# A change to a kernel

A Trainium2 kernel in raw Bass. Each change is traced through the code before it is run; then its result is given, and at the end why.

## The inputs

From the reference program:

~~~python
D_MODEL = 1024
BATCH = 1
SEQ = 1024
DEPTH = 2
DEC_BATCH = 8
DEC_SEQ = 1
PAST_LEN = 2048
PAGE_SIZE = 128
HEAD_DIM = 64
CONV_WIDTH = 256
CONV_K = 3
MLA_HEADS = 8
Q_RANK = 256
KV_RANK = 128
QK_NOPE = 64
QK_ROPE = 32
V_DIM = 64
ROPE_THETA = 10000.0
Q_BLOCK = 128
MLSTM_HEADS = 4
MLSTM_DH = 64
MLSTM_WIDTH = MLSTM_HEADS * MLSTM_DH
MLSTM_CHUNK = 64
MIX_WIDTH = CONV_WIDTH + MLA_HEADS * V_DIM + MLSTM_WIDTH
N_MIX_HEADS = MIX_WIDTH // HEAD_DIM
N_IN = 3 * CONV_WIDTH + Q_RANK + KV_RANK + QK_ROPE + 4 * MLSTM_WIDTH + 2 * MLSTM_HEADS
N_GROUPS = 4
EXPERTS_PER_GROUP = 8
N_EXPERTS = N_GROUPS * EXPERTS_PER_GROUP
TOP_K = 2
D_EXPERT = 256
MOE_BLOCK = 128
D_PLE = 256
DN_ALPHA = (2 * DEPTH) ** 0.25
DN_BETA = (8 * DEPTH) ** -0.25
LN_EPS = 1e-5
RMS_EPS = 1e-6
kernel_name = "hymba_conv_mla_mlstm_hmoe_step"
~~~

The reference program's inputs, by name, type and shape:

~~~text
x_prompt: float32 [1, 1024, 1024]
x_sample: float32 [8, 1, 1024]
cache_ckv: float32 [2, 160, 128, 128]
cache_krope: float32 [2, 160, 128, 32]
state_conv: float32 [2, 8, 2, 256]
state_mlstm_C: float32 [2, 8, 4, 64, 64]
state_mlstm_n: float32 [2, 8, 4, 64]
state_mlstm_m: float32 [2, 8, 4]
page_table: int32 [8, 16]
p_prompt: float32 [2, 1, 1024, 256]
p_sample: float32 [2, 8, 1, 256]
ln0_g: float32 [1024]
ln0_b: float32 [1024]
w_in: float32 [2, 1024, 2216]
conv_w: float32 [2, 3, 256]
q_norm_g: float32 [2, 256]
w_uq: float32 [2, 256, 768]
kv_norm_g: float32 [2, 128]
w_ukv: float32 [2, 128, 1024]
mlstm_gate_b: float32 [2, 8]
mix_norm_g: float32 [2, 1024]
w_out: float32 [2, 1024, 1024]
ln1_g: float32 [2, 1024]
ln1_b: float32 [2, 1024]
w_group: float32 [2, 1024, 4]
b_group: float32 [2, 4]
w_expert: float32 [2, 1024, 32]
b_expert: float32 [2, 32]
e_gate: float32 [2, 32, 1024, 256]
e_up: float32 [2, 32, 1024, 256]
e_down: float32 [2, 32, 256, 1024]
w_pe: float32 [2, 256, 1024]
w_pg: float32 [2, 1024, 1024]
ln2_g: float32 [2, 1024]
ln2_b: float32 [2, 1024]
~~~

## The kernel

This version passes the check below. Parts that the changes do not touch are left out, as marked.

~~~python
from contextlib import ExitStack, nullcontext
import concourse.bass as bass
from concourse import mybir
F32 = mybir.dt.float32
I32 = mybir.dt.int32
ALU = mybir.AluOpType
ACT = mybir.ActivationFunctionType
AX = mybir.AxisListType
ds = bass.ds
P = 128
D = 1024
KC = D // P
SEQ, DECB, PAST = 1024, 8, 2048
DEPTH = 2
TP = SEQ // P
NT = TP + 1
# ... lines 17 to 19 left out
CONVW, QR, KVR, ROPE, NOPE, VD = 256, 256, 128, 32, 64, 64
H, QK = 8, 96
HALF = ROPE // 2
# ... lines 23 to 31 left out
LN_EPS, RMS_EPS = 1e-5, 1e-6
SCALE = float(QK) ** -0.5
# ... lines 34 to 36 left out
XROWS = 2 * (SEQ + DECB) + P
def tile_turns(eng, tiles=NT):
    with eng.Fori(0, tiles // 2) as r:
# ... lines 40 to 43 left out
class Steps:
    def __init__(self, eng, sem, turn, steps):
        self.eng, self.sem, self.base, self.steps, self.n = eng, sem, turn * steps, steps, 0
    def did(self, ins):
        self.n += 1
        ins.then_inc(self.sem, 1)
    def wait(self):
        self.eng.wait_ge(self.sem, self.base + self.n)
# ... lines 52 to 69 stand in the diff
        return [self.sem(f"{name}{i}") for i in range(2)]
    def __exit__(self, *exc):
        if exc[0] is None and self.sems:
            nums = sorted(self.sems)
            firsts = [n for n in nums if n - 1 not in nums]
            for lo in firsts:
                hi = lo
                while hi + 1 in nums:
                    hi += 1
                self.nc.all_engine_barrier(sems_to_clear=range(lo, hi + 1))
        return self.ctx.__exit__(*exc)
def rows(t, n=P):
    return ds(t * P, n)
def of_layer(ap, layer):
    inner = "abcd"[:len(ap.shape) - 1]
    return ap[ds(layer, 1)].rearrange(f"l {' '.join(inner)} -> (l {inner[0]}) {' '.join(inner[1:])}")
def row_of_layer(ap, layer):
    return ap[ds(layer, 1), :].broadcast_to([P, ap.shape[1]])
def layer_norm_steps(dve, st, x, stats, mv, rstd_in, hold):
    st.did(dve.bn_stats(stats[:, 0, :], x[:, 0:512]))
    st.did(dve.bn_stats(stats[:, 1, :], x[:, 512:1024]))
    st.wait()
    dve.memset(hold, 0.0)
    st.did(dve.bn_aggr(mv, stats[:, :, :]))
    st.wait()
    st.did(dve.tensor_scalar(rstd_in, mv[:, 1:2], LN_EPS, None, ALU.add))
LX = KVR
class PagedCache:
# ... lines 98 to 105 left out
    def load(self, eng, d, layer, first, count, phase):
        n_phys = d["cache_ckv"].shape[1]
        with eng.Fori(0, count) as p:
# ... lines 109 to 115 left out
R_SLOTS = 3
# ... lines 117 to 121 left out
def stream_and_project(nc, d, layer, ident):
    w_tok, row = d["sb_weight"], d["sb_row"]
    entry = layer is None
    following = 0 if entry else (layer + 1) % DEPTH
    assert NT % R_SLOTS == 0
    with Phase(nc) as ph:
        name = "en" if entry else "co"
# ... lines 129 to 131 left out
        g = ph.sb(f"{name}_g", [P, D])
        b = ph.sb(f"{name}_b", [P, D])
        base = ph.sb(f"{name}_base", [P, R_SLOTS, D])
        o = ph.sb(f"{name}_o", [P, R_SLOTS, D])
        stats = ph.sb(f"{name}_stats", [P, 2, 6])
        mv = ph.sb(f"{name}_mv", [P, 2, 2])
        ve = ph.sb(f"{name}_ve", [P, 2])
        sd = ph.sb(f"{name}_sd", [P, 2])
        rs = ph.sb(f"{name}_rs", [P, 2])
        shift = ph.sb(f"{name}_shift", [P, 2])
        hold = ph.sb(f"{name}_hold", [1, 1])
        if entry:
            zero = ph.sb("en_zero", [P, N_IN])
            zero_stored = d["sw"]["zero_stored"]
        else:
            r1 = ph.sb("co_r1", [P, R_SLOTS, D])
            r2 = ph.sb("co_r2", [P, R_SLOTS, D])
            gathered = [d["sw"][f"gathered{i}"] for i in range(R_SLOTS)]
        tp = [ph.ps(f"{name}_tp{i}", [P, 4, P]) for i in range(2)]
        zp = [ph.ps(f"{name}_zp{i}", [P, 512]) for i in range(NZ)]
        gains, z_stored = ph.sem("gains"), ph.sem2("z_stored")
        loaded, stored = ([ph.sem(f"{n}{i}") for i in range(R_SLOTS)] for n in ("loaded", "stored"))
        w_loaded = [ph.sem(f"w_loaded{n}") for n in range(NZ)]
        free, var_ready, sqrt_done, a_steps, b_steps, o_ready, zeroed, scale_ready, gained = (
# ... lines 156 to 162 stand in the diff
                def load(t):
                    if t >= R_SLOTS:
                        sp.wait_ge(free, t - R_SLOTS + 1)
                    sp.dma_start(base[:, t % R_SLOTS, :], d["x_all" if entry else "BASE"][rows(t)]).then_inc(loaded[t % R_SLOTS], 16)
                def load_w(n):
# ... lines 168 to 170 left out
                for buf, which in ((g, "g"), (b, "b")):
                    src = d[f"ln0_{which}"].partition_broadcast(P) if entry else row_of_layer(d[f"ln2_{which}"], layer)
                    sp.dma_start(buf[:, :], src).then_inc(gains, 16)
# ... lines 174 to 199 left out
            @block.gpsimd
            def _(pool):
                if entry:
                    pool.memset(zero[:, :], 0.0).then_inc(zeroed, 1)
                    pool.wait_ge(zeroed, 1)
                    pool.dma_start(d["Z"][0:PAD], zero[0:PAD, :]).then_inc(zero_stored, 16)
                    pool.dma_start(d["XR"][XROWS - P:XROWS], zero[:, 0:D]).then_inc(zero_stored, 16)
                    pool.dma_start(d["YR"][XROWS - P:XROWS], zero[:, 0:D]).then_inc(zero_stored, 16)
                    pool.dma_start(d["Y"][SEQ:ROWS], zero[:, 0:D]).then_inc(zero_stored, 16)
# ... lines 209 to 211 left out
                def gather(t):
# ... lines 213 to 215 left out
                    if t == TP:
                        pool.memset(r1[:, s, :], 0.0).then_inc(zeroed, 1)
                        pool.memset(r2[:, s, :], 0.0).then_inc(zeroed, 1)
                        pool.wait_ge(zeroed, 2)
                    for k, r in ((0, r1), (1, r2)):
                        pool.indirect_dma_start(r[0:m, s, :], None, d["YR"], bass.IndirectOffsetOnAxis(ap=row[0:m, k, t:t + 1], axis=0),
                                                bounds_check=XROWS - P - 1, oob_is_err=True).then_inc(gathered[s], 16)
# ... lines 223 to 225 left out
            def _(pe):
                def transposes(t):
                    pe.wait_ge(o_ready, t + 1)
                    if t >= 1:
                        pe.wait_ge(xT_ready, 2 * t)
                    for c in range(KC):
                        last = pe.transpose(tp[c // 4][:, c % 4, :], o[:, t % R_SLOTS, c::KC], ident[:, :])
                        if c % 4 == 3:
                            last.then_inc(tp_done, 1)
# ... lines 235 to 261 left out
            def _(act):
                def root(t):
                    if t < NT:
                        act.wait_ge(var_ready, t + 1)
                        act.activation(sd[:, t % 2:t % 2 + 1], ve[:, t % 2:t % 2 + 1], ACT.Sqrt).then_inc(sqrt_done, 1)
                def normalise(t):
                    if t < NT:
                        s, k = t % R_SLOTS, t % 2
                        act.wait_ge(scale_ready, t + 1)
                        if t >= R_SLOTS:
                            act.wait_ge(stored[s], 16 * (t // R_SLOTS))
                        act.activation(o[:, s, :], base[:, s, :], ACT.Identity, bias=shift[:, k:k + 1], scale=rs[:, k:k + 1]).then_inc(free, 1)
                def store(t):
                    if t < NT:
                        act.wait_ge(o_ready, t + 1)
                        act.dma_start(d["y_all"][rows(t)], o[:, t % R_SLOTS, :]).then_inc(stored[t % R_SLOTS], 16)
                def copy_transposes(t):
                    for n in range(2):
                        act.wait_ge(tp_done, 2 * t + n + 1)
                        act.activation(xT[:, t % 2, 4 * n:4 * n + 4, :], tp[n][:, :, :], ACT.Copy).then_inc(xT_ready, 1)
# ... lines 282 to 308 left out
            def _(dve):
                def sum_and_variance(t):
                    s, r = t % R_SLOTS, t // R_SLOTS
                    st = Steps(dve, a_steps, t, 4 if entry else 6)
                    dve.wait_ge(loaded[s], 16 * (r + 1))
                    acc = base[:, s, :]
                    if not entry:
                        dve.wait_ge(gathered[s], 32 * (NT // R_SLOTS) * layer + 32 * (r + 1))
                        for k, rk in ((0, r1), (1, r2)):
                            st.did(dve.scalar_tensor_tensor(acc, rk[:, s, :], w_tok[:, k, t:t + 1], acc, ALU.mult, ALU.add))
                            st.wait()
                    layer_norm_steps(dve, st, acc, stats, mv[:, t % 2, :], ve[:, t % 2:t % 2 + 1], hold[:, :])
                    st.wait()
                    dve.sem_inc(var_ready, 1)
                    st.end()
                def scale(t):
                    k = t % 2
                    st = Steps(dve, b_steps, t, 1)
                    dve.wait_ge(sqrt_done, t + 1)
                    st.did(dve.reciprocal(rs[:, k:k + 1], sd[:, k:k + 1]))
                    st.wait()
                    dve.scalar_tensor_tensor(shift[:, k:k + 1], mv[:, k, 0:1], -1.0, rs[:, k:k + 1], ALU.mult, ALU.mult).then_inc(scale_ready, 1)
                    st.end()
                def gain(t):
                    s = t % R_SLOTS
                    dve.wait_ge(free, t + 1)
                    if t == 0:
                        dve.wait_ge(gains, 32)
                    dve.tensor_tensor(o[:, s, :], o[:, s, :], g[:, :], ALU.mult).then_inc(gained, 1)
                    dve.wait_ge(gained, t + 1)
                    dve.tensor_tensor(o[:, s, :], o[:, s, :], b[:, :], ALU.add).then_inc(o_ready, 1)
# ... lines 340 to 355 left out
def mla_prepare(nc, d, layer, ident, cache):
    with Phase(nc) as ph:
# ... lines 358 to 368 left out
        sd = ph.sb("mp_sd", [P, 2])
        rs = ph.sb("mp_rs", [P, 2])
# ... lines 371 to 380 left out
        tp = ph.ps("mp_tp", [P, 4, P])
# ... lines 382 to 388 left out
        w_split, lat_ready, tp_done = ph.sem("w_split"), ph.sem("lat_ready"), ph.sem("tp_done")
# ... lines 390 to 393 left out
        with nc.Block() as block:
            @block.sync
            def _(sp):
                sp.dma_start(zq[:, 0, :], d["Z"][PAD:PAD + P, C_Q:C_Q + MLA_COLS]).then_inc(z_first, 16)
                sp.dma_start(gq[:, :], row_of_layer(d["q_norm_g"], layer)).then_inc(g_loaded, 16)
                sp.dma_start(gkv[:, :], row_of_layer(d["kv_norm_g"], layer)).then_inc(g_loaded, 16)
                sp.dma_start(trig[:, :, :], d["c_trig"].rearrange("(t p) n -> p t n", p=P)).then_inc(g_loaded, 16)
                sp.dma_start(wuq[:, :, :], of_layer(d["w_uq"], layer).rearrange("(k p) n -> p k n", k=2)).then_inc(w_loaded, 16)
                sp.dma_start(wukv[:, :, :].rearrange("p h n -> p (h n)"), of_layer(d["w_ukv"], layer)).then_inc(w_loaded, 16)
                sp.dma_start(cache.table[:, :], d["page_table"]).then_inc(cache.table_loaded, 16)
                sp.dma_start(zq[:, 1:, :], d["Z"][PAD + P:PAD + ROWS, C_Q:C_Q + MLA_COLS].rearrange("(t p) n -> p t n", p=P)).then_inc(z_loaded, 16)
                sp.wait_ge(cache.table_loaded, 16)
                cache.load(sp, d, layer, 0, cache.COUNTS[0], 0)
# ... lines 407 to 409 left out
            def _(act):
# ... lines 411 to 417 left out
                def queries_out(t, s, r):
# ... lines 419 to 423 left out
                    act.dma_start(d["QT"][:, :, rows(t)].rearrange("h p n -> p h n"), qT[:, s]).then_inc(q_stored[s], 16)
                def turn(t, s, r, first, last_tile):
# ... lines 426 to 429 left out
                    for n in range(2):
                        act.wait_ge(q_done, 2 * t + n + 1)
                        act.activation(q[:, 4 * n:4 * n + 4, :], qp[n][:, :, :], ACT.Copy).then_inc(q_copied, 1)
                    act.wait_ge(kv_done, 2 * t + 2)
                    act.wait_ge(kv_stored[s], 16 * (3 * r + 1))
                    act.activation(v[:, s, :], vp[:, :], ACT.Copy).then_inc(v_ready, 1)
                    act.wait_ge(kT_ready, 3 * t + 4)
                    act.dma_start(d["KT"][:, :, rows(t)].rearrange("h p n -> p h n"), kT[:, s]).then_inc(kv_stored[s], 16)
                    act.wait_ge(v_ready, t + 2)
                    act.dma_start(d["V"][rows(t)], v[:, s, :]).then_inc(kv_stored[s], 16)
                    act.dma_start(of_layer(d["ckv_all"], layer)[rows(t)], ckvn[:, s, :]).then_inc(kv_stored[s], 16)
                    act.dma_start(of_layer(d["krope_all"], layer)[rows(t)], kpad[:, s, NOPE:]).then_inc(c_stored[s], 16)
# ... lines 442 to 448 left out
                act.activation(wuk[:, :, :], wukv[:, :, 0:NOPE], ACT.Copy).then_inc(w_split, 1)
                act.activation(wuv[:, :, :], wukv[:, :, NOPE:], ACT.Copy).then_inc(w_split, 1)
# ... lines 451 to 458 left out
            def _(dve):
# ... lines 460 to 484 left out
                def turn(t, s, r, first, last_tile):
                    st = Steps(dve, r_steps, t, ROTATE_STEPS)
                    dve.wait_ge(tp_done, t + 1)
                    dve.tensor_copy(cT[:, s, :, :], tp[:, 0:3, :]).then_inc(cT_ready, 1)
# ... lines 489 to 518 left out
            @block.tensor
            def _(pe):
# ... lines 521 to 526 left out
                def turn(t, s, r, first, last_tile):
                    pe.wait_ge(lat_ready, t + 1)
                    for c in range(2):
                        pe.transpose(tp[:, c, :], cqn[:, c * P:(c + 1) * P], ident[:, :])
                    pe.transpose(tp[:, 2, :], ckvn[:, s, :], ident[:, :])
                    pe.transpose(tp[0:QK, 3, :], kpad[:, s, :], ident[:, :]).then_inc(tp_done, 1)
# ... lines 533 to 548 left out
                skewed_turns(pe, turn)
                queries(NT - 1)
PAIRS = H // 2
AT_ORDER = [(7, 0), (6, 1), (5, 2), (4, 3)]
AT_AHEAD = 3
# ... lines 554 to 571 stand in the diff
    order = {n: i for i, n in enumerate(n for n in range(len(units)) if finished(n))}
    with Phase(nc) as ph:
        qT = ph.sb("at_qT", [QK, 2, 2, SEQ])
        kT = ph.sb("at_kT", [QK, 2, 2, SEQ])
        v = ph.sb("at_v", [P, 2, TP, 2 * VD])
        mask = ph.sb("at_mask", [P, P])
        wide = [[ph.sb(f"at_{name}{s}{size}", [P, 4 * (2 - size), P]) for s in range(2)] for name in ("p", "pT") for size in range(2)]
        probs, pT = wide[0:2], wide[2:4]
        mx = ph.sb("at_mx", [P, 4])
        nmx = ph.sb("at_nmx", [P, 4])
        total = ph.sb("at_total", [P, 4])
        inv = ph.sb("at_inv", [P, 2, 2, 2])
        oT = ph.sb("at_oT", [P, 2, P])
# ... lines 585 to 595 stand in the diff
        cwr = ph.sb("cv_wr", [P, 3, CONVW])
        cch = ph.sb("cv_cch", [P, 3, 2 * CONVW])
        cb = ph.sb("cv_b", [P, CONVW])
        u = ph.sb("cv_u", [P, 3, CONVW])
        yc = ph.sb("cv_y", [P, CONVW])
# ... lines 601 to 603 left out
        with nc.Block() as block:
            @block.sync
            def _(sp):
                sp.dma_start(mask[:, :], d["c_causal"]).then_inc(mask_loaded, 16)
                for j in range(PAIRS):
                    if j >= 2:
                        sp.wait_ge(o_done, 8 * (j - 1))
                    sp.dma_start(qT[:, j % 2], d["QT"][2 * j:2 * j + 2, :, 0:SEQ].rearrange("h p n -> p h n")).then_inc(loaded[j % 2], 16)
                    sp.dma_start(kT[:, j % 2], d["KT"][2 * j:2 * j + 2, :, 0:SEQ].rearrange("h p n -> p h n")).then_inc(loaded[j % 2], 16)
                    sp.dma_start(v[:, j % 2], d["V"][0:SEQ, 2 * j * VD:(2 * j + 2) * VD].rearrange("(b p) n -> p b n", p=P)).then_inc(loaded[j % 2], 16)
                    if j:
                        cache.load(sp, d, layer, cache.COUNTS[0] + 14 * (j - 1), 14 if j < PAIRS - 1 else 28, 1)
            @block.tensor
            def _(pe):
                def scores(n):
                    j, s, qb = units[n]
                    pe.wait_ge(loaded[j % 2], 48 * (j // 2 + 1))
                    before = n - (2 if small(n) else 4)
                    if before >= 0:
                        pe.wait_ge(p_ready, before + 1)
                    keys = (qb + 1) * P
                    for c in range(0, keys, 512):
                        last = pe.matmul(scores_of(n)[:, c:min(c + 512, keys)], qT[:, j % 2, s, qb * P:(qb + 1) * P],
                                         kT[:, j % 2, s, c:min(c + 512, keys)], start=True, stop=True)
                    last.then_inc(s_done, 1)
                def transposes(n):
                    pe.wait_ge(p_ready, n + 1)
                    for e, k, blocks in turned.of_unit[n]:
                        if k:
                            pe.wait_ge(copied[e], k)
                        for kb in blocks:
                            last = pe.transpose(tp[e][:, kb % 4, :], probs[small(n)][units[n][1]][:, kb, :], ident[:, :])
                        last.then_inc(tp_done[e], 1)
                def weighted(n):
                    j, _, qb = units[n]
# ... lines 639 to 668 stand in the diff
                dve.wait_ge(mask_loaded, 16)
                def maximum(n):
                    qb, k = units[n][2], n % 4
                    out = scores_of(n)
                    dve.wait_ge(s_done, n + 1)
                    diag = out[:, qb * P:(qb + 1) * P]
                    st.did(dve.tensor_tensor(diag, diag, mask[:, :], ALU.add))
                    st.wait()
                    st.did(dve.tensor_reduce(mx[:, k:k + 1], out[:, 0:(qb + 1) * P], AX.X, ALU.max))
                    st.wait()
                    dve.tensor_scalar(nmx[:, k:k + 1], mx[:, k:k + 1], -SCALE, None, ALU.mult).then_inc(mx_ready, 1)
                def copies(n):
                    for e, k, blocks in turned.of_unit[n]:
                        if e == 0:
                            dve.wait_ge(tp_done[0], k + 1)
                            dve.tensor_copy(pT[small(n)][units[n][1]][:, blocks[0]:blocks[-1] + 1, :],
                                            tp[0][:, blocks[0] % 4:blocks[-1] % 4 + 1, :]).then_inc(copied[0], 1)
                def normalised(n):
# ... lines 687 to 695 stand in the diff
                    if n < len(units):
                        copies(n)
# ... lines 698 to 707 stand in the diff
                    _, s, qb = units[n]
                    k = n % 4
                    act.wait_ge(mx_ready, n + 1)
                    act.activation(probs[small(n)][s][:, 0:qb + 1, :].rearrange("p b n -> p (b n)"), scores_of(n)[:, 0:(qb + 1) * P], ACT.Exp,
                                   bias=nmx[:, k:k + 1], scale=SCALE, accum_out=total[:, k:k + 1]).then_inc(p_ready, 1)
                def copies(n):
                    for e, k, blocks in turned.of_unit[n]:
                        if e == 1:
                            act.wait_ge(tp_done[1], k + 1)
                            act.activation(pT[small(n)][units[n][1]][:, blocks[0]:blocks[-1] + 1, :],
# ... lines 718 to 726 stand in the diff
                    exponentials(n)
# ... lines 728 to 737 stand in the diff
                for s in range(2):
                    act.wait_ge(y_stored[s], 16 * PAIRS // 2)
            @block.gpsimd
            def _(pool):
                IN_ALL = 64 * TP + 48
                pool.dma_start(cwr[:, :, :].rearrange("p k n -> p (k n)"),
                               d["conv_w"].rearrange("l k n -> l (k n)")[ds(layer, 1), :].broadcast_to([P, 3 * CONVW])).then_inc(cv_w, 16)
# ... lines 745 to 755 left out
                with pool.Fori(0, TP) as t:
# ... lines 757 to 766 left out
                    pool.dma_start(d["Y"][rows(t), 0:CONVW], yc[:, :]).then_inc(cv_out, 16)
# ... lines 768 to 778 left out
                st.base = 9 * TP
# ... lines 780 to 789 left out
def mlstm_prompt(nc, d, layer, ident, cache, sample):
    with Phase(nc) as ph:
# ... lines 792 to 836 left out
        v_steps, x_free, scaled, tp_done = ph.sem("v_steps"), ph.sem("x_free"), ph.sem("scaled"), ph.sem("tp_done")
        qT_ready, kT_ready, a_done, e_ready = ph.sem("qT_ready"), ph.sem("kT_ready"), ph.sem("a_done"), ph.sem("e_ready")
        d_ready, s_ready, n_done, u_done = ph.sem("d_ready"), ph.sem("s_ready"), ph.sem("n_done"), ph.sem("u_done")
        st_ready, den_ready, y_ready, so_ready = ph.sem("st_ready"), ph.sem("den_ready"), ph.sem("y_ready"), ph.sem("so_ready")
# ... lines 841 to 848 left out
        with nc.Block() as block:
            @block.sync
            def _(sp):
                sp.dma_start(gz[:, :, :], d["Z"][PAD:PAD + SEQ, C_MI:C_MI + 2 * NH].rearrange("(c p) n -> p c n", p=P)).then_inc(loaded0, 16)
                sp.dma_start(gbias[:, :], row_of_layer(d["mlstm_gate_b"], layer)).then_inc(loaded0, 16)
# ... lines 854 to 870 left out
            def _(pool):
                sample.clear(pool)
            @block.tensor
            def _(pe):
# ... lines 875 to 927 left out
            def _(dve):
# ... lines 929 to 982 left out
                def scale(v, t, s, r):
                    wi, ws = (cols[:, k, ds(t, 1), :].rearrange("p c h -> p (c h)") for k in (1, 2))
                    xq, xk, xv = (x[:, s, i * MW:(i + 1) * MW].rearrange("p (h n) -> p h n", h=NH) for i in range(3))
                    dve.wait_ge(x_loaded[s], 16 * (r + 1))
                    dve.wait_ge(n_done, t + 1)
                    v.did(dve.tensor_scalar(ks[:, s], xk, DH ** -0.5, None, ALU.mult))
                    v.did(dve.tensor_tensor(qs[:, s], xq, wi.unsqueeze(2).broadcast_to([P, NH, DH]), ALU.mult))
                    v.did(dve.tensor_copy(vx[:, s, :, 0:DH], xv))
                    v.wait()
                    v.did(dve.tensor_tensor(vw[:, s], vx[:, s], ws.unsqueeze(2).broadcast_to([P, NH, VX]), ALU.mult))
                    v.wait()
                    dve.sem_inc(scaled, 1)
# ... lines 995 to 1043 left out
            def _(act):
# ... lines 1045 to 1090 left out
        self.loaded = ph.sem("step_loaded")
# ... lines 1092 to 1114 left out
R_PT = R_WPE + 2 * ROW_B
# ... lines 1116 to 1151 left out
class SampleInputs:
# ... lines 1153 to 1161 left out
        self.loaded = ph.sem("sa_loaded")
        self.cleared = ph.sem("sa_cleared")
    def clear(self, pool):
        pool.memset(self.cn[:, :], 0.0).then_inc(self.cleared, 1)
        pool.memset(self.own[:, :, :], 0.0).then_inc(self.cleared, 1)
        pool.memset(self.qlat[:, :, :], 0.0).then_inc(self.cleared, 1)
        pool.memset(self.qrd[:, :, :, :], 0.0).then_inc(self.cleared, 1)
        pool.memset(self.krnT[:, :], 0.0).then_inc(self.cleared, 1)
# ... lines 1170 to 1182 left out
def sample_attention(nc, d, layer, ident, cache, step, sample, out):
# ... lines 1184 to 1187 left out
    NCH = PAGES + 1
    place = {r: n for n, r in enumerate(SA_ROUNDS)}
    with Phase(nc) as ph:
        S = ph.sb("sa_S", [P, 2, SK])
# ... lines 1192 to 1196 left out
        pT = ph.sb("sa_pT", [P, NCH, P])
# ... lines 1198 to 1201 left out
        inv = ph.sb("sa_inv", [P, 2])
# ... lines 1203 to 1209 left out
        prep, q_ready, tp_done, out_dve, out_act = (ph.sem(n) for n in ("prep", "q_ready", "tp_done", "out_dve", "out_act"))
        sc_done, S_ready, steps, mx_ready, p_ready = (ph.sem(n) for n in ("sc_done", "S_ready", "steps", "mx_ready", "p_ready"))
        o_done, on_ready, oT_done, ol_ready = (ph.sem(n) for n in ("o_done", "on_ready", "oT_done", "ol_ready"))
# ... lines 1213 to 1215 left out
        with nc.Block() as block:
            @block.sync
            def _(sp):
                step.load(sp, d, layer)
                out.load_first(sp, d, layer)
                sp.wait_ge(att_ready, 1)
                sp.dma_start(d["Y"][SEQ:SEQ + DECB, CONVW:CONVW + H * VD], att[:, :]).then_inc(out_done, 16)
                sp.wait_ge(out_done, 16)
            @block.gpsimd
            def _(pool):
                pool.memset(S[:, :, PAST + DECB:], 0.0).then_inc(S_padded, 1)
            @block.tensor
            def _(pe):
                def turned(r):
# ... lines 1230 to 1251 left out
                def scores(i):
                    g, n = divmod(i, 4)
                    r = place["T", i]
                    pe.wait_ge(out_dve, 3 * r + 3)
                    pe.wait_ge(out_act, 2 * r + 2)
                    if i >= 2:
                        pe.wait_ge(S_ready, i - 1)
                    out = scp[i % 2]
                    for j in range(4):
                        pe.matmul(out[32 * j:32 * j + 32, :], qlat[:, 4 * g + j, :], cT[:, i % 2, j].rearrange("p c n -> p (c n)"),
                                  start=True, stop=False, skip_group_check=True)
                    for c in range(4):
                        for j in range(4):
                            last = pe.matmul(out[32 * j:32 * j + 32, c * P:(c + 1) * P], qrd[:, 4 * g + j, c, :], krT[:, i % 2, j, :],
                                             start=False, stop=True, skip_group_check=True)
                    last.then_inc(sc_done, 1)
# ... lines 1268 to 1321 left out
            def _(dve):
                st = Steps(dve, steps, 0, 0)
                def copied(r):
# ... lines 1325 to 1340 left out
                def maximum(i):
                    g, n = divmod(i, 4)
                    dve.wait_ge(S_ready, i + 1)
                    st.did(dve.tensor_reduce(mxp[:, g, n:n + 1], S[:, g, n * 512:(n + 1) * 512], AX.X, ALU.max))
                    if n == 3:
                        st.wait()
                        st.did(dve.tensor_reduce(mx[:, g:g + 1], mxp[:, g, :], AX.X, ALU.max))
                        st.wait()
                        dve.tensor_scalar(nmx[:, g:g + 1], mx[:, g:g + 1], -SCALE, None, ALU.mult).then_inc(mx_ready, 1)
                def normalised(g):
                    dve.wait_ge(p_ready, g + 1)
                    st.did(dve.reciprocal(inv[:, g:g + 1], total[:, g:g + 1]))
                    st.wait()
                    dve.wait_ge(o_done, g + 1)
                    dve.tensor_scalar(on[:, g, :], misc[:, 0:KVR], inv[:, g:g + 1], None, ALU.mult).then_inc(on_ready, 1)
# ... lines 1356 to 1411 left out
                def exponentials(g):
                    act.wait_ge(mx_ready, g + 1)
                    act.activation(S[:, g, 0:PAST + DECB], S[:, g, 0:PAST + DECB], ACT.Exp, bias=nmx[:, g:g + 1], scale=SCALE,
                                   accum_out=total[:, g:g + 1]).then_inc(p_ready, 1)
# ... lines 1416 to 1432 left out
        self.nc, self.base = nc, base
    def at(self, name, offset, shape, dt=F32):
        return self.nc.alloc_sbuf_tensor_at(name, shape, dt, offset=self.base + offset)
SLOTS = 4
# ... lines 1437 to 1454 left out
def mix_route_experts(nc, d, layer, ident, step, out):
    w_tok, dx = d["sb_weight"], d["sb_row"]
    wout, mixg, y, g1, y_loaded = out.wout, out.mixg, out.y, out.g1, out.y_loaded
    place = out.place
    with Phase(nc) as ph:
# ... lines 1460 to 1462 left out
        sd = ph.sb("op_sd", [P, 16])
# ... lines 1464 to 1466 left out
        stats = ph.sb("op_stats", [P, 2, 6])
        mv = ph.sb("op_mv", [P, 2])
# ... lines 1469 to 1473 left out
        before = ph.sb("ro_before", [P, P])
        ones = ph.sb("ro_ones", [P, P])
        part = ph.sb("ro_part", [P, 1])
# ... lines 1477 to 1514 left out
        pT = place.at("op_pT", R_PT, [P, 2, 2, P])
# ... lines 1516 to 1534 left out
        bank = [ph.ps(f"op_bank{i}", [P, 512]) for i in range(8)]
# ... lines 1536 to 1547 left out
        y_ready, ty_done, ty_dve, ty_act, o_done = (ph.sem(n) for n in ("y_ready", "ty_done", "ty_dve", "ty_act", "o_done"))
        x_ready, var_ready, xd_done, h1_ready = (ph.sem(n) for n in ("x_ready", "var_ready", "xd_done", "h1_ready"))
# ... lines 1550 to 1555 left out
        loaded = [ph.sem(f"loaded{i}") for i in range(SLOTS)]
        stored = ph.sem2("stored")
        slot_free, tp_done, xT_dve, gu_done = (ph.sem(n) for n in ("slot_free", "tp_done", "xT_dve", "gu_done"))
# ... lines 1559 to 1565 left out
        with nc.Block() as block:
            @block.sync
            def _(sp):
# ... lines 1569 to 1618 left out
                for b in range(1, SLOTS):
                    row = row_of(b)
# ... lines 1621 to 1626 left out
                with sp.Fori(1, -(-BLOCKS // SLOTS)) as r:
                    for s in range(SLOTS):
                        b = SLOTS * r + s
                        with sp.If(b < used):
                            e, row = expert_of(b), row_of(b)
# ... lines 1632 to 1635 left out
            def _(pool):
                pool.wait_ge(dx_ready, 1)
                for t in range(NT):
                    m = P if t < TP else DECB
                    for k in range(2):
                        pool.indirect_dma_start(d["XR"], bass.IndirectOffsetOnAxis(ap=dx[0:m, k, t:t + 1], axis=0),
                                                h1[0:m, t, :], None, bounds_check=XROWS - P - 1, oob_is_err=True).then_inc(scattered, 16)
            @block.tensor
            def _(pe):
                def y_turned(t):
# ... lines 1646 to 1792 left out
            def _(act):
# ... lines 1794 to 1875 left out
                def turn(now, before, after):
# ... lines 1877 to 1880 left out
                    if before:
                        b0, s0, r0 = before
                        k = SLOTS // 2 * r0 + s0 // 2
                        row = act.value_load(tab[0:1, ds(4 * b0 + 1, 1)], min_val=0, max_val=XROWS - P)
# ... lines 1885 to 1894 left out
            def _(dve):
# ... lines 1896 to 2104 left out
                do(TT(rank[:, :, :], rank[:, :, :], start[:, :].unsqueeze(1).broadcast_to([P, NT, NE]), ALU.add))
# ... lines 2106 to 2110 left out
                do(TS(tx[:, :], bincl[:, :], part[:, 0:1], None, ALU.is_le))
# ... lines 2112 to 2116 left out
                do(dve.scalar_tensor_tensor(tabf[:, 1:2], part[:, :], float(P), tabf[:, 1:2], ALU.mult, ALU.add))
# ... lines 2118 to 2127 left out
                def rows_turned(b, s, r):
                    for n in range(2):
                        dve.wait_ge(tp_done, 2 * b + n + 1)
                        dve.tensor_copy(xT[:, s % 2, 4 * n:4 * n + 4, :], tpe[n]).then_inc(xT_dve, 1)
                def turn(now, before, after):
# ... lines 2133 to 2138 left out
                    if before:
                        b0, s0, r0 = before
                        dve.wait_ge(stored[s0 % 2], 16 * (SLOTS // 2 * r0 + s0 // 2 + 1))
                        dve.wait_ge(y_done, b0 + 1)
                        dve.tensor_copy(ye[:, s0 % 2, 0:512], yp[0][:, :]).then_inc(y_dve, 1)
                        dve.wait_ge(slot_free, b0 + SLOTS + 1)
                        dve.tensor_copy(ye[:, s0 % 2, 512:], yp[1][:, :]).then_inc(y_dve, 1)
                    if now:
                        dve.wait_ge(ht_done, b + 1)
# ... lines 2148 to 2154 stand in the diff
        d[name] = nc.dram_tensor(f"scratch_{name}", shape, F32, kind="Internal").ap()
    with ExitStack() as ctx:
        ident = ctx.enter_context(nc.sbuf_tensor("ident", [P, P], F32))
        d["sb_weight"] = ctx.enter_context(nc.sbuf_tensor("route_weight", [P, 2, NT], F32))
        d["sb_row"] = ctx.enter_context(nc.sbuf_tensor("route_row", [P, 2, NT], mybir.dt.uint32))
        d["sw"] = {n: ctx.enter_context(nc.semaphore(f"sw_{n}")) for n in
                   ("zero_stored", "cv_w", "cv_in", "cv_out", "cv_state", "scattered", "gathered0", "gathered1", "gathered2")}
        with Phase(nc) as ph:
            got = ph.sem("ident_loaded")
            with nc.Block() as block:
                @block.sync
                def _(sp):
# ... lines 2167 to 2173 stand in the diff
                with Phase(nc) as prompt:
                    cache = PagedCache(prompt)
                    sample = SampleInputs(prompt)
                    mla_prepare(nc, d, layer, ident, cache)
                    attention(nc, d, layer, ident, cache)
# ... lines 2179 to 2185 stand in the diff
    inv = (np.float32(10000.0) ** (-np.arange(HALF, dtype=np.float32) / np.float32(HALF))).astype(np.float32)
    pos = np.concatenate([np.arange(SEQ), np.full(P, PAST)]).astype(np.float32)
    ang = (pos[:, None] * inv).astype(np.float32)
    q, k = np.arange(P)[:, None], np.arange(P)[None, :]
# ... lines 2190 to 2202 left out
OUTS = [("y_all", (ROWS, D)), ("ckv_all", (DEPTH, ROWS, KVR)), ("krope_all", (DEPTH, ROWS, ROPE)),
# ... lines 2204 to 2206 left out
PLAIN = ["cache_ckv", "cache_krope", "state_conv", "state_mlstm_C", "state_mlstm_n", "state_mlstm_m", "page_table",
         "ln0_g", "ln0_b", "w_in", "conv_w", "q_norm_g", "w_uq", "kv_norm_g", "w_ukv", "mlstm_gate_b", "mix_norm_g",
         "w_out", "ln1_g", "ln1_b", "e_gate", "e_up", "e_down", "w_pe", "w_pg", "ln2_g", "ln2_b"]
def laid_out(inputs):
# ... lines 2211 to 2214 left out
    a["x_all"] = np.concatenate([xp, xs, np.zeros((rest, D), np.float32)], 0)
    pp, ps = np.asarray(inputs["p_prompt"])[:, 0], np.asarray(inputs["p_sample"])[:, :, 0]
    a["p_all"] = np.concatenate([pp, ps, np.zeros((DEPTH, rest, DPLE), np.float32)], 1)
# ... lines 2218 to 2229 left out
    for n, shape in OUTS:
# ... lines 2231 to 2240 left out
~~~

## The check

Each version is built for the chip and then run in the instruction-level simulator with its race detector on. The run must end, and the outputs must be finite and agree with the reference within bounds. A version can fail by a data race, a semaphore race, a deadlock, NaN or inf, wrong values, a read of memory that it has not written, or a refusal by the build. The simulator fills memory that was never written with NaN and refuses most reads of bytes that still belong to an earlier tile. The race detector takes semaphore waits and drains, with what follows from them, as order. Queue order serves between TensorE's matmuls and transposes, except in the row-tile case below; on another engine it does not order a compute instruction's write after an earlier compute instruction's read, whatever the distance. It also counts as data races, when nothing orders them, two engines on one PSUM bank and 32-partition quadrant, reads included; two matmuls from different row tiles of one tiling mode into one bank and quadrant; and two Pool instructions in which different Q7 cores both read or both write the same 16 partitions, the cores being counted from each operand's start partition. A wait on an engine's compute instruction covers its earlier compute instructions. Most reads of SBUF or PSUM bytes last written under another tensor's name are refused, padding included.

## Change 1, to the kernel above

~~~diff
--- before.py
+++ after.py
@@ -52,18 +52,22 @@
     def end(self):
         assert self.n == self.steps, (self.n, self.steps)
 class Phase:
+    made = {}
     def __init__(self, nc):
         self.nc, self.sems = nc, []
     def __enter__(self):
         self.ctx = ExitStack()
         self.ctx.__enter__()
         return self
+    def fresh(self, name):
+        self.made[name] = self.made.get(name, 0) + 1
+        return name if self.made[name] == 1 else f"{name}_{self.made[name]}"
     def sb(self, name, shape, dt=F32):
-        return self.ctx.enter_context(self.nc.sbuf_tensor(name, shape, dt))
+        return self.ctx.enter_context(self.nc.sbuf_tensor(self.fresh(name), shape, dt))
     def ps(self, name, shape, dt=F32):
-        return self.ctx.enter_context(self.nc.psum_tensor(name, shape, dt))
+        return self.ctx.enter_context(self.nc.psum_tensor(self.fresh(name), shape, dt))
     def sem(self, name):
-        s = self.ctx.enter_context(self.nc.semaphore(name))
+        s = self.ctx.enter_context(self.nc.semaphore(self.fresh(name)))
         self.sems.append(s.num)
         return s
     def sem2(self, name):
@@ -156,7 +160,7 @@
             ph.sem(n) for n in ("free", "var_ready", "sqrt_done", "a_steps", "b_steps", "o_ready", "zeroed", "scale_ready", "gained"))
         tp_done, xT_ready, z_done, z_ready, z_ended = (ph.sem(n) for n in ("tp_done", "xT_ready", "z_done", "z_ready", "z_ended"))
         def projecting(eng):
-            return nullcontext() if entry else eng.If(layer + 1 < LAYERS)
+            return nullcontext()
         with nc.Block() as block:
             @block.sync
             def _(sp):
@@ -554,18 +558,13 @@
 AT_UNITS = [(j, s, qb) for j in range(PAIRS) for turn in AT_ORDER for s in range(2) for qb in turn]
 class TurnedGroups:
     def __init__(self):
-        self.of_unit, self.of_output = {}, {}
+        self.of_unit = {}
         count = [0, 0]
-        for n in range(len(AT_UNITS) + 2):
-            if n < len(AT_UNITS):
-                _, s, qb = AT_UNITS[n]
-                parts = [(1, range(0, 4)), (0, range(4, qb + 1))] if qb >= 4 else [(1 - s, range(0, qb + 1))]
-                self.of_unit[n] = [(e, count[e] + (0 if k == 0 or parts[0][0] != e else 1), blocks) for k, (e, blocks) in enumerate(parts)]
-                for e, _ in parts:
-                    count[e] += 1
-            if n >= 2 and AT_UNITS[n - 2][1] == 1:
-                self.of_output[n - 2] = count[0]
-                count[0] += 1
+        for n, (_, s, qb) in enumerate(AT_UNITS):
+            parts = [(1, range(0, 4)), (0, range(4, qb + 1))] if qb >= 4 else [(1 - s, range(0, qb + 1))]
+            self.of_unit[n] = [(e, count[e], blocks) for e, blocks in parts]
+            for e, _ in parts:
+                count[e] += 1
 def attention(nc, d, layer, ident, cache):
     units, turned = AT_UNITS, TurnedGroups()
     finished = lambda n: 0 <= n < len(units) and units[n][1] == 1
@@ -585,11 +584,11 @@
         y = ph.sb("at_y", [P, 2, TP, 2 * VD])
         sc = [ph.ps(f"at_s{i}", [P, SEQ]) for i in range(2)] + [ph.ps("at_s2", [P, 512])]
         tp = [ph.ps(f"at_tp{i}", [P, 4, P]) for i in range(2)]
-        op = ph.ps("at_o", [P, P])
+        op = ph.ps("at_o", [P, 4, P])
         mask_loaded, loaded, y_stored = ph.sem("mask_loaded"), ph.sem2("loaded"), ph.sem2("y_stored")
         s_done, steps, mx_ready, p_ready = ph.sem("s_done"), ph.sem("steps"), ph.sem("mx_ready"), ph.sem("p_ready")
         tp_done, copied = ph.sem2("tp_done"), ph.sem2("copied")
-        o_done, oT_ready = ph.sem("o_done"), ph.sem("oT_ready")
+        o_done, oT_ready, y_turned, y_ready = ph.sem("o_done"), ph.sem("oT_ready"), ph.sem("y_turned"), ph.sem("y_ready")
         scores_of = lambda n: sc[2] if units[n][2] < 4 else sc[units[n][1]]
         small = lambda n: int(units[n][2] < 4)
         cw = ph.sb("cv_w", [P, CONVW, 3])
@@ -639,30 +638,30 @@
                     for m in (n - 2, n):
                         for e, k, _ in turned.of_unit[m]:
                             pe.wait_ge(copied[e], k + 1)
-                    if order[n]:
-                        pe.wait_ge(oT_ready, order[n])
+                    if order[n] >= 2:
+                        pe.wait_ge(oT_ready, order[n] - 1)
                     for kb in range(qb + 1):
                         for g in range(4):
                             part = slice(32 * g, 32 * g + 32)
-                            last = pe.matmul(op[part, :], v[:, j % 2, kb, part], pT[small(n)][g // 2][:, kb, :],
+                            last = pe.matmul(op[part, order[n] % 2, :], v[:, j % 2, kb, part], pT[small(n)][g // 2][:, kb, :],
                                              start=(kb == 0), stop=(kb == qb), skip_group_check=True)
                     last.then_inc(o_done, 1)
                 def output_turned(n):
-                    k = turned.of_output[n]
                     pe.wait_ge(oT_ready, order[n] + 1)
-                    pe.wait_ge(copied[0], k)
-                    pe.transpose(tp[0][:, 0, :], oT[:, order[n] % 2, :], ident[:, :]).then_inc(tp_done[0], 1)
+                    if order[n] >= 2:
+                        pe.wait_ge(y_ready, order[n] - 1)
+                    pe.transpose(op[:, 2 + order[n] % 2, :], oT[:, order[n] % 2, :], ident[:, :]).then_inc(y_turned, 1)
                 for n in range(AT_AHEAD):
                     scores(n)
                 for n in range(len(units) + 2):
                     if n < len(units):
                         transposes(n)
+                    if n + AT_AHEAD < len(units):
+                        scores(n + AT_AHEAD)
                     if finished(n - 1):
                         weighted(n - 1)
                     if finished(n - 2):
                         output_turned(n - 2)
-                    if n + AT_AHEAD < len(units):
-                        scores(n + AT_AHEAD)
             @block.vector
             def _(dve):
                 st = Steps(dve, steps, 0, 0)
@@ -687,9 +686,9 @@
                     j, _, qb = units[n]
                     if qb == AT_ORDER[0][0] and j >= 2:
                         dve.wait_ge(y_stored[j % 2], 16 * (j // 2))
-                    dve.wait_ge(tp_done[0], turned.of_output[n] + 1)
-                    dve.tensor_tensor(y[:, j % 2, qb, :].rearrange("p (s n) -> p s n", s=2), tp[0][:, 0, :].rearrange("p (s n) -> p s n", s=2),
-                                      inv[:, n // 4 % 2, small(n), :].unsqueeze(2).broadcast_to([P, 2, VD]), ALU.mult).then_inc(copied[0], 1)
+                    dve.wait_ge(y_turned, order[n] + 1)
+                    dve.tensor_tensor(y[:, j % 2, qb, :].rearrange("p (s n) -> p s n", s=2), op[:, 2 + order[n] % 2, :].rearrange("p (s n) -> p s n", s=2),
+                                      inv[:, n // 4 % 2, small(n), :].unsqueeze(2).broadcast_to([P, 2, VD]), ALU.mult).then_inc(y_ready, 1)
                 for n in range(AT_AHEAD):
                     maximum(n)
                 for n in range(len(units) + 2):
@@ -698,10 +697,10 @@
                         dve.wait_ge(p_ready, n + 1)
                         st.did(dve.reciprocal(inv[:, n // 4 % 2, small(n), units[n][1]:units[n][1] + 1], total[:, n % 4:n % 4 + 1]))
                         st.wait()
+                    if n + AT_AHEAD < len(units):
+                        maximum(n + AT_AHEAD)
                     if finished(n - 2):
                         normalised(n - 2)
-                    if n + AT_AHEAD < len(units):
-                        maximum(n + AT_AHEAD)
             @block.scalar
             def _(act):
                 def exponentials(n):
@@ -718,9 +717,11 @@
                                            tp[1][:, blocks[0] % 4:blocks[-1] % 4 + 1, :], ACT.Copy).then_inc(copied[1], 1)
                 def output_out(n):
                     act.wait_ge(o_done, order[n] + 1)
-                    act.activation(oT[:, order[n] % 2, :], op[:, :], ACT.Copy).then_inc(oT_ready, 1)
+                    if order[n] >= 2:
+                        act.wait_ge(y_turned, order[n] - 1)
+                    act.activation(oT[:, order[n] % 2, :], op[:, order[n] % 2, :], ACT.Copy).then_inc(oT_ready, 1)
                 def pair_stored(j):
-                    act.wait_ge(copied[0], turned.of_output[16 * j + 15] + 1)
+                    act.wait_ge(y_ready, 8 * (j + 1))
                     act.dma_start(d["Y"][0:SEQ, CONVW + 2 * j * VD:CONVW + (2 * j + 2) * VD].rearrange("(b p) n -> p b n", p=P),
                                   y[:, j % 2]).then_inc(y_stored[j % 2], 16)
                 for n in range(AT_AHEAD):
@@ -728,10 +729,10 @@
                 for n in range(len(units) + 2):
                     if n < len(units):
                         copies(n)
+                    if n + AT_AHEAD < len(units):
+                        exponentials(n + AT_AHEAD)
                     if finished(n - 1):
                         output_out(n - 1)
-                    if n + AT_AHEAD < len(units):
-                        exponentials(n + AT_AHEAD)
                     if n % 16 == 2 and n > 2:
                         pair_stored(n // 16 - 1)
                 pair_stored(PAIRS - 1)
@@ -2148,7 +2149,114 @@
                         dve.tensor_copy(heT[:, s % 2, :, :], htp[s % 2]).then_inc(hT_ready, 1)
                 rows_turned(0, 0, 0)
                 overlapped_turns(dve, used, turn)
+def combine_last(nc, d, layer, ident):
+    w_tok, row = d["sb_weight"], d["sb_row"]
+    with Phase(nc) as ph:
+        g = ph.sb("fi_g", [P, D])
+        b = ph.sb("fi_b", [P, D])
+        base = ph.sb("fi_base", [P, NT, D])
+        r1 = ph.sb("fi_r1", [P, NT, D])
+        r2 = ph.sb("fi_r2", [P, NT, D])
+        o = ph.sb("fi_o", [P, 4, D])
+        diag = ph.sb("fi_diag", [P, 2, NT, P])
+        stats = ph.sb("fi_stats", [P, 2, 2, 6])
+        mv = ph.sb("fi_mv", [P, 2, 2])
+        ve = ph.sb("fi_ve", [P, 2])
+        sd = ph.sb("fi_sd", [P, 2])
+        rs = ph.sb("fi_rs", [P, 2])
+        shift = ph.sb("fi_shift", [P, 2])
+        acc = [ph.ps(f"fi_acc{i}", [P, D]) for i in range(4)]
+        gains = ph.sem("gains")
+        loaded, gathered = ([ph.sem(f"{n}{t}") for t in range(NT)] for n in ("loaded", "rows_in"))
+        stored = [ph.sem(f"stored{i}") for i in range(4)]
+        zeroed, diag_ready, summed, stat_steps = (ph.sem(n) for n in ("zeroed", "diag_ready", "summed", "stat_steps"))
+        var_ready, sqrt_done, rs_ready, scale_ready, scaled, gained, o_ready = (
+            ph.sem(n) for n in ("var_ready", "sqrt_done", "rs_ready", "scale_ready", "scaled", "gained", "o_ready"))
+        with nc.Block() as block:
+            @block.sync
+            def _(sp):
+                for t in range(NT):
+                    sp.dma_start(base[:, t, :], d["BASE"][rows(t)]).then_inc(loaded[t], 16)
+                    if t == 0:
+                        for buf, which in ((g, "ln2_g"), (b, "ln2_b")):
+                            sp.dma_start(buf[:, :], row_of_layer(d[which], layer)).then_inc(gains, 16)
+                for t in range(NT):
+                    sp.wait_ge(o_ready, t + 1)
+                    sp.dma_start(d["y_all"][rows(t)], o[:, t % 4, :]).then_inc(stored[t % 4], 16)
+                for s in range(4):
+                    sp.wait_ge(stored[s], 16 * len(range(s, NT, 4)))
+            @block.gpsimd
+            def _(pool):
+                for t in range(NT):
+                    m = P if t < TP else DECB
+                    if t == TP:
+                        pool.wait_ge(zeroed, 2)
+                    for k, r in ((0, r1), (1, r2)):
+                        pool.indirect_dma_start(r[0:m, t, :], None, d["YR"], bass.IndirectOffsetOnAxis(ap=row[0:m, k, t:t + 1], axis=0),
+                                                bounds_check=XROWS - P - 1, oob_is_err=True).then_inc(gathered[t], 16)
+            @block.tensor
+            def _(pe):
+                pe.wait_ge(diag_ready, 2 * NT)
+                for t in range(NT):
+                    pe.wait_ge(loaded[t], 16)
+                    if t >= 4:
+                        pe.wait_ge(scaled, t - 3)
+                    for n in range(2):
+                        pe.matmul(acc[t % 4][:, n * 512:(n + 1) * 512], ident[:, :], base[:, t, n * 512:(n + 1) * 512], start=True, stop=False)
+                    pe.wait_ge(gathered[t], 32)
+                    for n in range(2):
+                        for k, r in ((0, r1), (1, r2)):
+                            last = pe.matmul(acc[t % 4][:, n * 512:(n + 1) * 512], diag[:, k, t, :], r[:, t, n * 512:(n + 1) * 512],
+                                             start=False, stop=(k == 1))
+                        last.then_inc(summed, 1)
+            @block.vector
+            def _(dve):
+                dve.memset(r1[:, TP, :], 0.0).then_inc(zeroed, 1)
+                dve.memset(r2[:, TP, :], 0.0).then_inc(zeroed, 1)
+                def sum_and_variance(t):
+                    k = t % 2
+                    for n in range(2):
+                        dve.wait_ge(summed, 2 * t + n + 1)
+                        dve.bn_stats(stats[:, k, n, :], acc[t % 4][:, n * 512:(n + 1) * 512]).then_inc(stat_steps, 1)
+                    dve.wait_ge(stat_steps, 3 * t + 2)
+                    dve.bn_aggr(mv[:, k, :], stats[:, k, :, :]).then_inc(stat_steps, 1)
+                    dve.wait_ge(stat_steps, 3 * t + 3)
+                    dve.tensor_scalar(ve[:, k:k + 1], mv[:, k, 1:2], LN_EPS, None, ALU.add).then_inc(var_ready, 1)
+                def scale(t):
+                    k = t % 2
+                    dve.wait_ge(sqrt_done, t + 1)
+                    dve.reciprocal(rs[:, k:k + 1], sd[:, k:k + 1]).then_inc(rs_ready, 1)
+                    dve.wait_ge(rs_ready, t + 1)
+                    dve.scalar_tensor_tensor(shift[:, k:k + 1], mv[:, k, 0:1], -1.0, rs[:, k:k + 1], ALU.mult, ALU.mult).then_inc(scale_ready, 1)
+                def gain(t):
+                    s = t % 4
+                    dve.wait_ge(scaled, t + 1)
+                    if t == 0:
+                        dve.wait_ge(gains, 32)
+                    dve.tensor_tensor(o[:, s, :], o[:, s, :], g[:, :], ALU.mult).then_inc(gained, 1)
+                    dve.wait_ge(gained, t + 1)
+                    dve.tensor_tensor(o[:, s, :], o[:, s, :], b[:, :], ALU.add).then_inc(o_ready, 1)
+                for t in range(NT):
+                    sum_and_variance(t)
+                    if t:
+                        gain(t - 1)
+                    scale(t)
+                gain(NT - 1)
+            @block.scalar
+            def _(act):
+                for t in range(NT):
+                    for k in range(2):
+                        act.activation(diag[:, k, t, :], ident[:, :], ACT.Copy, scale=w_tok[:, k, t:t + 1]).then_inc(diag_ready, 1)
+                for t in range(NT):
+                    k = t % 2
+                    act.wait_ge(var_ready, t + 1)
+                    act.activation(sd[:, k:k + 1], ve[:, k:k + 1], ACT.Sqrt).then_inc(sqrt_done, 1)
+                    act.wait_ge(scale_ready, t + 1)
+                    if t >= 4:
+                        act.wait_ge(stored[t % 4], 16 * (t // 4))
+                    act.activation(o[:, t % 4, :], acc[t % 4][:, :], ACT.Identity, bias=shift[:, k:k + 1], scale=rs[:, k:k + 1]).then_inc(scaled, 1)
 def decoder_trunk(nc, d):
+    Phase.made.clear()
     for name, shape in (("Z", (PAD + ROWS, N_IN)), ("XR", (XROWS, D)), ("YR", (XROWS, D)),
                         ("Y", (ROWS, D)), ("QT", (H, QK, ROWS)), ("KT", (H, QK, ROWS)), ("V", (ROWS, H * VD)),
                         ("BASE", (ROWS, D))):
@@ -2167,7 +2275,7 @@
                     sp.dma_start(ident[:, :], d["c_ident"]).then_inc(got, 16)
                     sp.wait_ge(got, 16)
         stream_and_project(nc, d, None, ident)
-        with nc.Fori(0, LAYERS) as layer:
+        for layer in range(LAYERS):
             with Phase(nc) as samples:
                 step = StepInputs(samples)
                 out = OutputInputs(nc, samples)
@@ -2179,7 +2287,9 @@
                     mlstm_prompt(nc, d, layer, ident, cache, sample)
                     sample_attention(nc, d, layer, ident, cache, step, sample, out)
                 mix_route_experts(nc, d, layer, ident, step, out)
-            stream_and_project(nc, d, layer, ident)
+            if layer + 1 < LAYERS:
+                stream_and_project(nc, d, layer, ident)
+        combine_last(nc, d, LAYERS - 1, ident)
 LAYERS = DEPTH
 def constants():
     import numpy as np
~~~

### Trace

1. Hunks, in order.
 - `Phase`: `fresh` gives each SBUF, PSUM and semaphore name a suffix from its second use.
 - `projecting` becomes `nullcontext()`.
 - `TurnedGroups`: `of_output` is gone, so group counts cover only the probability transposes into `tp[0]`, `tp[1]`.
 - `attention`: `op` grows from `[P, P]` to `[P, 4, P]`, and semaphores `y_turned` and `y_ready` are added.
 - PE: `weighted` writes `op[part, order[n] % 2, :]` with a looser `oT_ready` wait; `output_turned` writes `op[:, 2 + order[n] % 2, :]`; `scores(n + AT_AHEAD)` moves up.
 - DVE: `normalised` reads `op` and increments `y_ready`; `maximum` moves up.
 - ACT: `output_out` reads `op[:, order[n] % 2, :]` and waits on `y_turned`; `pair_stored` waits on `y_ready`; `exponentials` moves up.
 - `combine_last` is new, with `fi_` buffers, four two-bank `acc` tensors and its own semaphores.
 - `decoder_trunk`: a Python layer loop, with `combine_last` after the final layer.

2. Names and layer loop. `fresh` covers `sb`, `ps` and `sem`. `place.at("op_pT", ...)` goes through `alloc_sbuf_tensor_at(name, ...)` without it, so the same name is now made once per layer. Does the builder refuse that? No printed line tells, so no finding rests on it. `ds(layer, 1)` and `32 * (NT // R_SLOTS) * layer` take plain integers. The projecting call now runs only for `layer + 1 < LAYERS`, which matches the old `If`.

3. PSUM space in `attention`. `sc` holds two tensors of 1024 fp32 (2 banks each) and one of 512 (1 bank), 5 banks. `tp` takes 2. `op` is 4·128·4 = 2048 bytes, exactly 1 bank. The total is 8, so it fits. All four slots of `op` therefore lie in one bank, and every access covers all four quadrants.

4. Unit order. `AT_UNITS` starts (s0,qb7), (s0,qb0), (s1,qb7), (s1,qb0), (s0,qb6), and so on. `finished` holds for n = 2, 3, 6, 7, ..., so `order[2]=0`, `order[3]=1`, `order[6]=2`.

5. Group counts by hand. Unit 0: e1 k0, e0 k0. Unit 1: e1 k1. Unit 2: e1 k2, e0 k1. Unit 3: e0 k2. Unit 4: e1 k3, e0 k3. The waits `copied[e] >= k` before reuse and `tp_done[e] >= k+1` before copying agree with these counts, so dropping `of_output` leaves no gap in `tp`.

6. PE against ACT on the `op` bank. At PE turn n=3, `weighted(2)` writes `op[:, 0, :]` and raises `o_done` to 1. At ACT turn n=3, `output_out(2)` waits `o_done >= 1` and reads `op[:, 0, :]`. At PE turn n=4, `weighted(3)` writes `op[:, 1, :]`. What holds that write until the ACT read is done?
 The wait is `if order[n] >= 2: pe.wait_ge(oT_ready, order[n] - 1)`. With `order[3] = 1` it is skipped. Before the change `if order[n]: pe.wait_ge(oT_ready, order[n])` gave `oT_ready >= 1` here, exactly that ACT read.

7. Indirect orders for the same pair. Between the two `weighted` calls PE runs `transposes(4)` and `scores(7)`.
 - `transposes(4)` waits `p_ready >= 5`, and `copied[1] >= 3`, which is ACT's `copies(2)` of turn 2. It also waits `copied[0] >= 3`, which is DVE's `copies(3)`.
 - `scores(7)` is small (qb 1), so `before = 5` and it waits `p_ready >= 6`, which is `exponentials(5)`, issued at ACT turn 2.
 - `weighted(3)` waits `copied[1] >= 2` (unit 1) and `copied[0] >= 3` (unit 3).
 ACT issues `output_out(2)` at turn 3, after `copies(3)` and `exponentials(6)`. Every ACT increment waited for lies before it. DVE's `copies(3)` waits only `tp_done[0]`; no DVE instruction up to there waits on `oT_ready` or `y_turned`. `output_turned(2)`, the PE call that waits `oT_ready >= 1`, comes after `weighted(3)` in turn 4. Nothing orders the pair.

8. Does the slot split protect it? Slots 0 and 1 are different columns of one 2 KiB bank. The Trainium skill's PSUM page states that two different engines on one bank and quadrant collide even at disjoint columns, and that the hardware does not stall. The check counts that as a data race, reads included. The suspicion ends as a finding.

9. Middle trip. `weighted(7)` has order 3 and waits `oT_ready >= 2`, which leaves the read of order 2 free. At PE turn 8, `transposes(8)` and `scores(11)` wait on earlier ACT work, as in step 7. The same hole repeats.

10. DVE against the bank. `normalised(2)` at DVE turn 4 waits `y_turned >= 1` and reads `op[:, 2, :]`. PE's `output_turned(3)` at turn 5 writes `op[:, 3, :]`; it waits `oT_ready >= 2`, and the `y_ready` wait is skipped at order 1. ACT's `output_out(3)` waits `o_done >= 2`, not `y_ready`, and reads slot 1 of the bank. `normalised(2)` is thus unordered with that ACT read as well, a second conflict.

11. `has_written`. A `start=True` matmul clears the bank's bits on its quadrant, but the PE groups in `op` run one after another and finished data stays. No wrong sum arises from that.

12. `combine_last`. SBUF: 4+4+36+36+36+16 KiB plus 9 KiB of `diag`, about 141 KiB, which fits. PSUM: four tensors of 2 banks, 8 in all, with each matmul in one bank. DVE `bn_stats` waits `summed`; ACT reads `acc` after `scale_ready`, which follows both statistics; PE reuses a tensor after `scaled >= t-3`. `r1[:, TP, :]` is zeroed under `zeroed >= 2` before the 8-row gather. `o` slot reuse waits `stored[t % 4] >= 16 * (t // 4)`. `mv`, `rs` and `shift` of parity k are reused after `gain(t-1)`, which waits `scaled >= t`. Final values are waited before the clear. All close.

13. Weighing. The build outcome on the repeated `at` name cannot be told from the printed lines. Deadlock does not show: the `y_ready` waits and ACT's `y_turned` wait point at earlier turns, and DVE's `y_turned` wait at PE's transpose of the same turn, which waits for no DVE work of that turn. The unordered PE write and ACT read in the `op` bank is present on every schedule, first at orders 0 and 1 of layer 0, with the DVE read beside it. The forecast is a data race by PSUM bank conflict.

Verdict before the run: it fails with a data race (chance of passing: 4 in 100).

### Result

The version failed with a data race.

~~~text
PsumBankConflict: PSUM bank conflict (core 0): Activation READ(at_o) and the earlier PE WRITE(at_o) both use PSUM bank 7, partitions 0-31, and nothing orders them: the earlier instruction is PE instruction #751 and engine Activation is only synchronized with PE instructions through #742.
Prior Instruction I-2193 :  PE Matmult wait:S[copied0]>=3 out=[dt.float32@at_o_set+128:[[512, 32], [1, 128]]] in=[dt.float32@at_pT01_set:[[512, 128], [1, 128]], dt.float32@at_v_set:[[2048, 128], [1, 32]]] start_tensor_calc=True stop_tensor_calc=True tile_size=(128, 32) tile_position=(0, 0) 
Current Instruction I-4321 : ACT Activation wait:S[o_done]>=1 out=[dt.float32@at_oT_set:[[256, 128], [1, 128]]] in=[dt.float32@at_o_set:[[512, 128], [1, 128]], 0, 1, 0] func=ActivationFunctionType.Copy  update:S[oT_ready]++1
~~~

## Trying a fix

Step 6 found this: I-2193, PE #751, writes at_o+128, slot 1, in weighted(3); I-4321, waiting o_done>=1, reads slot 0 in output_out(2), synchronized only through PE #742. Bank 7 needs one complete PE, ACT and DVE order, including step 10's reads.

~~~diff
--- before.py
+++ after.py
@@ -639,6 +639,8 @@
                         for e, k, _ in turned.of_unit[m]:
                             pe.wait_ge(copied[e], k + 1)
-                    if order[n] >= 2:
-                        pe.wait_ge(oT_ready, order[n] - 1)
+                    if order[n]:
+                        pe.wait_ge(oT_ready, order[n])
+                        if order[n] % 2 == 0:
+                            pe.wait_ge(y_ready, order[n])
                     for kb in range(qb + 1):
                         for g in range(4):
@@ -648,7 +650,7 @@
                     last.then_inc(o_done, 1)
                 def output_turned(n):
-                    pe.wait_ge(oT_ready, order[n] + 1)
-                    if order[n] >= 2:
-                        pe.wait_ge(y_ready, order[n] - 1)
+                    pe.wait_ge(oT_ready, order[n] + 2 - order[n] % 2)
+                    if order[n] % 2:
+                        pe.wait_ge(y_ready, order[n])
                     pe.transpose(op[:, 2 + order[n] % 2, :], oT[:, order[n] % 2, :], ident[:, :]).then_inc(y_turned, 1)
                 for n in range(AT_AHEAD):
~~~

Each pair of orders becomes one chain: weighted, ACT read, weighted, ACT read, transpose, DVE read, transpose, DVE read, then the next pair. Every awaited ACT or DVE read depends only on PE work already issued, so no cycle appears; the last even order 30 waits for 32 ACT reads, and weighted order 31 precedes it. PSUM stays at 8 banks. The remaining risk is combine_last, which the first run never reached, particularly its phase-local gather semaphores. Chance of passing: 77 in 100.

The patched version passed the check.

The run confirms that one order over the `op` bank clears the reported conflict and that `combine_last` passes; the patched version was not run on a chip. The patch cures the fault by ordering. It gives up the change's looser `oT_ready` and `y_ready` waits, so PE, ACT and DVE never overlap on `op`, while the slots, the moved calls and the separate output path stay. The edited waits in `weighted` and `output_turned` were not tested singly.

## Why change 1 failed

The rule, in the check and on the Trainium skill's PSUM page, goes by bank and quadrant; disjoint columns do not help. Before the change, `pe.wait_ge(oT_ready, order[n])` protected these lines, and the output transpose used `tp[0]`, outside this bank. By that page a chip would be harmed when the accesses overlap: `PSUM_COLLISION`, status 1004 and mostly wrong data for the reader (not run).

The trace in hindsight. The cause was right. Steps 6 to 8 decided it: the skipped `oT_ready` wait at order 1 and the shared bank.

Step 3 is false in "every access covers all four quadrants": each `weighted` matmul writes 32 partitions, and the message names 0-31. Step 12 is false in "`mv`, `rs` and `shift` of parity k are reused after `gain(t-1)`": `sum_and_variance(t)` rewrites `mv` before it; `gain(t-2)`, waiting `scaled >= t-1`, covers `mv`. Step 11 is false in "run one after another": the four groups `g` of one `weighted` call alternate inside the `kb` loop; each has a quadrant of its own, so its conclusion that no wrong sum arises still holds.

Step 2 left the repeated `op_pT` name open; both versions built, so it is not refused. Step 10's second conflict follows from the code, but no run reported it. The patched version removes it: `output_turned(2)` waits `oT_ready >= 2`, so the ACT read in `output_out(3)` comes before that transpose, and `normalised(2)` waits for the transpose. `output_turned(3)` then waits `y_ready >= 1`, so it follows the DVE read.

To carry over. When a PSUM tensor is split into slots inside one bank and a wait is loosened to match the slots, check each two engines by bank and quadrant, starting with the first trips that the new guard skips.
